# A change to a kernel

A Trainium2 kernel in raw Bass. Each change is traced through the code before it is run; then its result is given, and at the end why.

## The inputs

From the reference program:

~~~python
D_MODEL = 1024
BATCH = 1
SEQ = 256
DEPTH = 2
GRID_W = 64
CTX_LEN = 256
N_MIXERS = 3
EXPAND = 2
E_WIDTH = EXPAND * D_MODEL
HEAD_DIM = 128
N_Q_HEADS = E_WIDTH // HEAD_DIM
N_KV_HEADS = max(1, N_Q_HEADS // 4)
Q_PER_KV = N_Q_HEADS // N_KV_HEADS
KV_WIDTH = N_KV_HEADS * HEAD_DIM
WINDOW = 128
ATTN_BLOCK = 128
ROPE_THETA = 10000.0
S5_GROUP = 16
S5_GROUPS = E_WIDTH // S5_GROUP
S5_STATE = 64
S5_CHUNK = 128
HG_HEAD_DIM = 128
HG_HEADS = E_WIDTH // HG_HEAD_DIM
HG_CHUNK = 64
ATTN_IN = 2 * E_WIDTH + 2 * KV_WIDTH
S5_IN = 2 * E_WIDTH
HG_IN = 5 * E_WIDTH
NORM_EPS = 1e-5
NEG_INF = -1e30
A_GROUPS = 8
A_GROUP_DIM = 64
A_WIDTH = A_GROUPS * A_GROUP_DIM
A_CHUNK = 128
B_HEADS = 8
B_HEAD_DIM = 64
B_WIDTH = B_HEADS * B_HEAD_DIM
B_BRANCHES = ((128, 1), (512, 4), (2048, 16))
B_BLOCK = 128
C_HEADS = 4
C_DK = 128
C_DV = 256
C_GATE_RANK = 16
C_TAU = 16.0
C_CHUNK = 64
D_FF = 2816
CONV_W = 3
EPS = 1e-6
NEG = -1e30
N_EVEN = (DEPTH + 1) // 2
N_ODD = DEPTH // 2
def setup_inputs(seed=0):
    out = dict(first_inputs(seed))
    for name, value in second_inputs(seed + 1).items():
        if name != "x":
            out[name + "_2"] = value
    return out
def setup_inputs(seed=0):
    import zlib
    import numpy as np
    out = dict(_drawn_inputs(seed))
    spreads = {}
    factors = {'ctx': 8.0,
     'c_ctx': 4.273,
     'ada_b': 8.0,
     'attn_sink': 8.0,
     's5_w_in': 3.814,
     's5_lam_re': 64.0,
     's5_lam_im': 64.0,
     's5_log_step': 64.0,
     's5_b_re': 64.0,
     's5_b_im': 64.0,
     's5_c_re': 64.0,
     's5_c_im': 64.0,
     's5_d': 4.176,
     's5_glu_w': 8.0,
     's5_glu_b': 8.0,
     'ev_a_ln_g_2': 3.061,
     'ev_a_ln_b_2': 8.0,
     'ev_q_g_2': 7.619,
     'ev_k_g_2': 7.746,
     'ffn_conv_b_2': 6.837}
    for name, (base, spread) in spreads.items():
        noise = np.random.default_rng([zlib.crc32(name.encode()), seed]).standard_normal(out[name].shape)
        drawn = base * np.exp(spread * noise) if base else spread * noise
        out[name] = jnp.asarray(drawn.astype(out[name].dtype))
    for name, factor in factors.items():
        out[name] = (out[name] * factor).astype(out[name].dtype)
    return out
~~~

## The kernel

This version passes the check below. Parts that the changes do not touch are left out, as marked.

~~~python
from contextlib import ExitStack, contextmanager
import numpy as np
import concourse.bass as bass
from concourse import mybir
F32 = mybir.dt.float32
F32R = mybir.dt.float32r
I32 = mybir.dt.int32
ALU = mybir.AluOpType
ACT = mybir.ActivationFunctionType
AX = mybir.AxisListType.X
P = 128
DM = 1024
# ... lines 13 to 29 left out
class Chain:
    def __init__(self, eng, sem, passed=None):
        self.eng, self.sem, self.base, self.k, self.passed = eng, sem, 0, 0, passed
# ... lines 33 to 39 left out
    def loop(self, trips, per):
        start = self.base + self.k
        with self.eng.Fori(0, trips) as i:
# ... lines 43 to 46 left out
class Core:
    def __init__(self, nc, ctx, d):
        self.nc, self.d = nc, d
        sb = lambda name, shape: ctx.enter_context(nc.sbuf_tensor(f"resident_{name}", shape, F32))
# ... lines 51 to 58 left out
    def load(self, eng, slot, src):
        eng.dma_start(self.ring[:, slot, :], src).then_inc(self.landed[slot], 16)
# ... lines 61 to 75 left out
        def sb(s, n, shape, dt=F32):
            return s.ctx.enter_context(nc.sbuf_tensor(f"{name}_{n}", shape, dt))
        def ps(s, n, shape):
            return s.ctx.enter_context(nc.psum_tensor(f"{name}_{n}", shape, F32))
        def sem(s, n):
            s.sems.append(nc.alloc_semaphore(name=f"{name}_{n}"))
            return s.sems[-1]
# ... lines 83 to 85 left out
def prefetch(core, eng, units):
    for s in range(2):
        core.load(eng, s, units[s])
def stream_loads(core, sp, tiles, groups, halves, ntt, mm_done, half_used):
    if halves == 2:
        with sp.Fori(0, groups - 1) as i:
            sp.wait_ge(half_used, i + 1)
            core.load(sp, 0, tiles[i * 2 + 2])
            sp.wait_ge(mm_done, i * ntt + ntt)
            core.load(sp, 1, tiles[i * 2 + 3])
        return
    if groups > 3:
        with sp.Fori(0, (groups - 2) // 2) as i:
            for s in range(2):
                sp.wait_ge(mm_done, i * (2 * ntt) + (s + 1) * ntt)
                core.load(sp, s, tiles[i * 2 + 2 + s])
    for u in range(2 + (groups - 2) // 2 * 2, groups):
        sp.wait_ge(mm_done, (u - 1) * ntt)
        core.load(sp, u % 2, tiles[u])
def stream_products(core, pe, groups, halves, ntt, lhs, bank, mm_done, half_used, free, rows=P, after=None):
    def group(g, parity):
        for sem, n in free:
            pe.wait_ge(sem, g * n + 1)
        for h in range(halves):
            ub = parity * halves + h
            slot = ub % 2
            nth = (g * halves + h - slot) // 2 if isinstance(g, int) else None
            if nth is None:
                turn_tiles = halves
                pe.wait_ge(core.landed[slot], turn * (16 * turn_tiles) + 16 * (core.used[slot] + ub // 2 + 1))
            else:
                pe.wait_ge(core.landed[slot], 16 * (core.used[slot] + nth + 1))
# ... lines 118 to 126 left out
    if groups > 3:
        with pe.Fori(0, groups // 2) as turn:
# ... lines 129 to 137 left out
def stream_turns(eng, groups):
    def run(body):
        if groups > 3:
            with eng.Fori(0, groups // 2) as i:
# ... lines 142 to 150 left out
class Split:
    def __init__(self, core, ph, groups, halves, ntt, mm_done, src=None, lhs=None):
        self.core, self.groups, self.halves, self.ntt, self.mm_done, self.src = core, groups, halves, ntt, mm_done, src
        part = lambda name, shape: ph.sb(name, shape, F32R)
        self.w = [part("w_lead", [P, 2, HK, NW]), part("w_rest", [P, 2, HK, NW])]
        if src is not None:
            lhs = [part("x_lead", [P, halves * KT, ntt * P]), part("x_rest", [P, halves * KT, ntt * P])]
# ... lines 158 to 163 left out
    def loads(self, sp, tiles):
        n = self.groups * self.halves
        if n > 4:
            with sp.Fori(0, (n - 2) // 2) as i:
                for s in range(2):
                    sp.wait_ge(self.rest_made, i * 4 + 2 * (s + 1))
                    self.core.load(sp, s, tiles[i * 2 + 2 + s])
        for u in range(2 + (n - 2) // 2 * 2 if n > 4 else 2, n):
            sp.wait_ge(self.rest_made, 2 * (u - 1))
            self.core.load(sp, u % 2, tiles[u])
# ... lines 174 to 225 left out
    def turns(self, eng, ahead, body):
        looped = (self.groups - 2) // 2 if self.groups > 4 else 0
        if looped:
            with eng.Fori(0, looped) as i:
# ... lines 230 to 235 left out
    def products(self, pe, bank, free):
# ... lines 237 to 256 left out
        if looped:
            with pe.Fori(0, looped) as turn:
# ... lines 259 to 266 left out
def modulation(core, xc):
    nc, d = core.nc, core.d
    with phase(core, "ada") as ph:
# ... lines 270 to 279 left out
        ptab, qtab = ph.sb("ptab", [P, GD, 2, CH + 1]), ph.sb("qtab", [P, GD, 2 * CH])
# ... lines 281 to 338 left out
def modulated_transposes(core, name, layer, hT, xc, parts=None):
    nc = core.nc
    with phase(core, name) as ph:
        lead_made = ph.sem("lead_made")
        rest_made = ph.sem("rest_made")
        if parts is not None:
# ... lines 345 to 348 left out
        with ph.block() as block:
# ... lines 350 to 359 left out
            def _(act):
# ... lines 361 to 366 left out
                if parts is not None:
                    for h in range(2):
# ... lines 369 to 371 left out
                        nc.scalar.activation(parts[0][:, ks], hT[:, ks], ACT.Copy).then_inc(lead_made, 1)
            @block.vector
            def _(dve):
# ... lines 375 to 380 left out
                if parts is not None:
                    for h in range(2):
                        dve.wait_ge(lead_made, h + 1)
                        ks = slice(h * HK, (h + 1) * HK)
                        nc.vector.tensor_tensor(parts[1][:, ks], hT[:, ks], parts[0][:, ks].bitcast(F32), ALU.subtract).then_inc(rest_made, 1)
def attention_projection(core, hparts, q, kn, v, z):
    nc, d = core.nc, core.d
    with phase(core, "qkvz") as ph:
# ... lines 389 to 397 left out
        with ph.block() as block:
# ... lines 399 to 406 left out
            def _(act):
# ... lines 408 to 416 left out
                with act.Fori(0, 2) as i:
# ... lines 418 to 426 left out
            def _(dve):
# ... lines 428 to 431 left out
                def rotate(g, s, dst):
                    split.ahead_vector(dve, g, s)
                    for t in range(LT):
# ... lines 435 to 438 left out
                        nc.vector.tensor_tensor(straight[:, t, :].rearrange("p (h w) -> p h w", h=4), ps[s][t][:].rearrange("p (h w) -> p h w", h=4),
                                                cos[:, t, :].unsqueeze(1).to_broadcast([P, 4, P]), ALU.mult)
                        for b in range(2):
                            last = nc.vector.tensor_tensor(y4[:, :, :, b, :], x4[:, :, :, 1 - b, :],
                                                           tb(sin, b).unsqueeze(1).to_broadcast([P, 4, 2, 32]), ALU.mult)
# ... lines 444 to 460 left out
def attention(core, q, kn, v, z, kT, work, yzT):
    nc, d = core.nc, core.d
    SC = HD ** -0.5
    with phase(core, "attn") as ph:
# ... lines 465 to 489 left out
        def schedule(eng, chain, per, step):
            for i in (-1, 0, 1):
                step(i, i % 2)
            turns = (NH - 4) // 2
            loop = chain.loop(turns, per) if chain else eng.Fori(0, turns)
            with loop as n:
                for s in range(2):
                    step(n * 2 + 2 + s, s)
            for i in range(2 + 2 * turns, NH + 2):
                step(i, i % 2)
        def exists(i, shift=0):
            return not isinstance(i, int) or 0 <= i + shift < NH
        with ph.block() as block:
            @block.gpsimd
            def _(pool):
                heads = lambda h: nc.gpsimd.tensor_copy(qs.rearrange("p (t w) -> p t w", t=TT), q[:, :, bass.ts(h, HD)]).then_inc(qs_ready, 1)
                heads(0)
                with pool.Fori(0, NH - 1) as h:
# ... lines 508 to 510 left out
            def _(pe):
# ... lines 512 to 567 left out
                def step(i, s):
                    if exists(i, 1):
                        scores(i + 1)
                    if exists(i, -2):
                        turn_outputs(i - 2)
                    if exists(i):
                        turn_probabilities(i)
                    if exists(i, 2):
                        turn_queries(i + 2)
                    if exists(i, -1):
                        mix(i - 1, 1 - s)
                schedule(pe, None, 0, step)
            @block.scalar
            def _(act):
                act.dma_start(mask[:], d["attn_mask"][:]).then_inc(loads, 16)
                act.dma_start(sink[:], d["attn_sink"][0:1, :].to_broadcast([P, NH])).then_inc(loads, 16)
# ... lines 584 to 601 left out
                def step(i, s):
                    if exists(i, -2):
                        act.wait_ge(yz_turned, i)
                        nc.scalar.activation(yzT[:, i - 2, :], ps_t[:], ACT.Copy).then_inc(yzT_ready, 1)
                    if exists(i):
                        act.wait_ge(p_turned, i * 3 + 2)
                        act.wait_ge(pv_ready, i + 1)
                        nc.scalar.activation(pT[s][:, 0, :], ps_p[0][:], ACT.Copy).then_inc(pT_act, 1)
                    if exists(i, 2):
                        queries(i + 2)
                    if exists(i, 1):
                        exponentials(i + 1)
                act.wait_ge(q_turned, 1)
                nc.scalar.activation(qT[:], ps_t[:], ACT.Copy).then_inc(qT_ready, 1)
                schedule(act, None, 0, step)
            @block.vector
            def _(dve):
# ... lines 619 to 633 left out
                def step(i, s):
                    if exists(i):
                        dve.wait_ge(exp_ready, i + 1)
                        chain.run(nc.vector.tensor_tensor(tot[:], den[:], esk[:], ALU.add))
                        chain.run(nc.vector.reciprocal(rden[s][:], tot[:]))
                    if exists(i, 1):
                        maxima(i + 1)
                    if exists(i):
                        for b in (1, 2):
                            dve.wait_ge(p_turned, i * 3 + 2 + b)
                            if b == 1:
                                dve.wait_ge(pv_ready, i + 1)
                            nc.vector.tensor_copy(pT[s][:, b, :], ps_p[b][:]).then_inc(pT_dve, 1)
                    if exists(i, -1):
                        dve.wait_ge(pv_ready, i + 2)
                        dve.wait_ge(yz_turned, i)
                        for t in range(TT):
                            last = nc.vector.scalar_tensor_tensor(out=yz[:, t, :], in0=ps_y[:, t, :], scalar=rden[1 - s][:, t:t + 1],
                                                                  in1=z[:, t, bass.ts(i - 1, HD)], op0=ALU.mult, op1=ALU.mult)
                        last.then_inc(yz_ready, 1)
                schedule(dve, chain, 10, step)
# ... lines 655 to 665 left out
def residual_norm(core, name, layer, weights, tiles, xs, yzT, following):
    nc, d = core.nc, core.d
    n = len(xs)
    with phase(core, name) as ph:
# ... lines 670 to 681 left out
        with ph.block() as block:
# ... lines 683 to 690 left out
            def _(act):
                for r in rows:
                    act.dma_start(gate[:, r, :], d["mod"][layer:layer + 1, r, 2 * DM:3 * DM].to_broadcast([P, DM])).then_inc(rows_ready, 16)
                act.dma_start(g_row[:], d["ln_g"][layer:layer + 1, :].to_broadcast([P, DM])).then_inc(rows_ready, 16)
                act.dma_start(b_row[:], d["ln_b"][layer:layer + 1, :].to_broadcast([P, DM])).then_inc(rows_ready, 16)
# ... lines 696 to 719 left out
SG = 16
SN = E // SG
SS = 64
CH = 8
LC, CC = NL // CH, NC // CH
GD = 2 * SN
BG = 4
BD = 2 * BG
NB = SN // BG
# ... lines 729 to 776 left out
def s5_tables(core, ph, ptab, qtab, a8):
# ... lines 778 to 783 left out
    def on_scalar(act):
        act.dma_start(T["lr"][:], d["s5_lam_re"][:]).then_inc(loads, 16)
        act.dma_start(T["li"][:], d["s5_lam_im"][:]).then_inc(loads, 16)
        act.dma_start(T["dt"][:], d["s5_log_step"][:].to_broadcast([P, GD])).then_inc(loads, 16)
# ... lines 788 to 794 left out
    def on_vector(dve):
# ... lines 796 to 811 left out
        for part in (TP2, TP3):
            chain.run(v.scalar_tensor_tensor(out=V("r"), in0=V("k"), scalar=-part, in1=V("r"), op0=ALU.mult, op1=ALU.add))
# ... lines 814 to 837 left out
        for n in range(CH + 1):
            for r in range(2):
                k = n if r == 0 else CH - n
# ... lines 841 to 845 left out
            if n < CH:
# ... lines 847 to 852 left out
                for r in range(2):
                    i = n if r == 0 else CH - 1 - n
                    dst_r = qtab[:, :, i].rearrange("p (g r) -> p g r", r=2)[:, :, r]
                    dst_i = qtab[:, :, CH + i].rearrange("p (g r) -> p g r", r=2)[:, :, r]
# ... lines 857 to 870 left out
def s5_chunk_inputs(core, qtab, S, u8):
    nc, d = core.nc, core.d
    with phase(core, "s5a") as ph:
        def two(n, shape):
            return [ph.sb(f"{n}{s}", shape) for s in range(2)]
        bab = two("bab", [P, 2, BD, SG])
        uc = two("uc", [LC + CC, CH, BG * SG])
        uo = two("uo", [LC + CC, BG, P])
        ub = two("ub", [P, BG, LC + CC])
        w = two("w", [P, BD, P])
        wT = two("wT", [P, BD, P])
        parts = [[core.ring[:, s, m * BD * P:(m + 1) * BD * P].rearrange("p (g w) -> p g w", g=BD) for m in range(2)] for s in range(2)]
        ps_u = [ph.ps(f"ps_u{s}", [P, BG, LC + CC]) for s in range(2)]
        ps_w = [[ph.ps(f"ps_w{s}{i}", [P, BG, P]) for i in range(2)] for s in range(2)]
        ps_s = [ph.ps(f"ps_s{i}", [P, BD, LC + CC]) for i in range(2)]
# ... lines 886 to 888 left out
        cols = lambda b: bass.ts(b, BD)
        ident = core.ident
        spread_q = lambda b, part: qtab[:, cols(b), part * CH:(part + 1) * CH].unsqueeze(3).to_broadcast([P, BD, CH, SG])
        spread_b = lambda s, part: bab[s][:, part].unsqueeze(2).to_broadcast([P, BD, CH, SG])
        by_token = lambda m: m.rearrange("p g (i m) -> p g i m", i=CH)
        HB = NB // 2
        def steps(eng, step, lead):
            for b in range(-lead, 0):
                step(b, b % 2, None)
            with eng.Fori(0, HB - 1) as n:
                for s in range(2):
                    step(n * 2 + s, s, n)
            for b in (NB - 2, NB - 1):
                step(b, b % 2, HB - 1)
        def exists(b, shift):
            return not isinstance(b, int) or 0 <= b + shift < NB
        with ph.block() as block:
            @block.sync
            def _(sp):
                def loads(b, s):
                    sp.dma_start(bab[s][:], d["s5_bab"][b]).then_inc(b_landed[s], 16)
                    sp.dma_start(uc[s][:], d["u"].rearrange("(c i) n -> c i n", i=CH)[:, :, bass.ts(b, BG * SG)]).then_inc(u_landed[s], 16)
                for s in range(2):
                    loads(s, s)
                with sp.Fori(0, HB - 1) as n:
# ... lines 914 to 919 left out
                sp.wait_ge(w_made, NB + 2)
                prefetch(core, sp, d["s5_w_z"])
            @block.gpsimd
            def _(pool):
                with pool.Fori(0, HB) as n:
                    for s in range(2):
# ... lines 926 to 929 left out
                        nc.gpsimd.tensor_tensor(by_token(parts[s][1]), spread_q(b, 1), spread_b(s, 1), ALU.mult).then_inc(t2_made, 1)
            @block.vector
            def _(dve):
# ... lines 933 to 935 left out
                def weights(b, s, n):
                    dve.wait_ge(b_landed[s], n * 16 + 16)
                    dve.wait_ge(w_made, b + 1)
                    nc.vector.tensor_tensor(by_token(parts[s][0]), spread_q(b, 0), spread_b(s, 0), ALU.mult).then_inc(t1_made, 1)
# ... lines 940 to 943 left out
                    nc.vector.tensor_tensor(w[s][:], parts[s][0], parts[s][1], ALU.add).then_inc(w_made, 1)
                def step(b, s, n):
                    if exists(b, 2):
                        weights(b + 2, s, 0 if n is None else n + 1)
                    if exists(b, 0):
                        dve.wait_ge(s_made, b + 3)
                        by_dir = lambda r, steps: S[:, steps, cols(b)].rearrange("p s (g r) -> p g s r", r=2)[:, :, :, r]
                        of_dir = lambda r, chunks: ps_s[s][:].rearrange("p (g r) c -> p g r c", r=2)[:, :, r, chunks]
                        dve_copy(nc, by_dir(0, slice(CC, CC + LC)), of_dir(0, lat))
                        nc.vector.tensor_copy(by_dir(0, slice(0, CC)), of_dir(0, con))
                        nc.vector.tensor_copy(by_dir(1, slice(CC, CC + LC)), of_dir(1, lat)[:, :, ::-1])
                        nc.vector.tensor_copy(by_dir(1, slice(0, CC)), of_dir(1, con)[:, :, ::-1]).then_inc(s_kept, 1)
                steps(dve, step, 2)
            @block.scalar
            def _(act):
# ... lines 959 to 961 left out
                def order(b, s, n):
                    act.wait_ge(u_landed[s], n * 16 + 16)
                    act.wait_ge(turned, b + 1)
                    nc.scalar.activation(uo[s][:].rearrange("c g (i m) -> c g i m", i=CH)[:, :, ::-1, :],
                                         uc[s][:].rearrange("c i (g m) -> c g i m", g=BG), ACT.Copy).then_inc(u_ordered, 1)
                def step(b, s, n):
                    if exists(b, 2):
                        order(b + 2, s, 0 if n is None else n + 1)
                    if exists(b, 1):
                        act.wait_ge(turned, b + 4)
                        act.wait_ge(s_made, b + 2)
                        for i in range(2):
                            nc.scalar.activation(wT[1 - s][:, i * BG:(i + 1) * BG, :], ps_w[1 - s][i][:], ACT.Copy)
                        nc.scalar.activation(ub[1 - s][:], ps_u[1 - s][:], ACT.Copy).then_inc(wT_ready, 1)
                        for r, i in ((0, 0), (1, CH - 1)):
                            last = nc.scalar.activation(qtab[:, cols(b + 1), :].rearrange("p (g r) m -> p g r m", r=2)[:, :, r, :],
                                                        w[1 - s][:].rearrange("p (g r) m -> p g r m", r=2)[:, :, r, i * SG:(i + 1) * SG], ACT.Copy)
                        act.wait_ge(wT_ready, b + 4)
                        nc.scalar.activation(u8[:, bass.ts(b + 1, BG), :], ub[1 - s][:, :, 0:LC], ACT.Copy).then_inc(u_kept, 1)
                steps(act, step, 2)
            @block.tensor
            def _(pe):
                prime(pe, s_made, 2)
                prime(pe, turned, 2)
                def step(b, s, n):
                    if exists(b, 1):
                        pe.wait_ge(w_made, b + 4)
                        pe.wait_ge(u_ordered, b + 2)
                        pe.wait_ge(wT_ready, b + 2)
                        for c in range(BD):
                            nc.tensor.transpose(ps_w[1 - s][c // BG][:, c % BG, :], w[1 - s][:, c, :], ident[:])
                        for g in range(BG):
                            last = nc.tensor.transpose(ps_u[1 - s][:, g, :], uo[1 - s][:, g, :], ident[0:LC + CC, 0:LC + CC])
                        last.then_inc(turned, 1)
                    if exists(b, 0):
                        pe.wait_ge(wT_ready, b + 3)
                        pe.wait_ge(s_kept, b + 1)
                        for c in range(BD):
                            last = nc.tensor.matmul(ps_s[s][:, c, :], wT[s][:, c, :], ub[s][:, c // 2, :], start=True, stop=True)
                        last.then_inc(s_made, 1)
                steps(pe, step, 2)
def s5_carry(core, a8, S, hT):
    nc, d = core.nc, core.d
    CUT = (0, 112, 224, GD)
    with phase(core, "s5c") as ph:
        t1, t2 = ph.sb("t1", [P, GD]), ph.sb("t2", [P, GD])
        zb = [ph.sb(f"zb{s}", [P, LT, NW]) for s in range(2)]
        ps = [[ph.ps(f"ps{s}{t}", [P, NW]) for t in range(LT)] for s in range(2)]
        carried, pool_steps, pool_passed, mm_done, z_made = [ph.sem(n) for n in "carried pool_steps pool_passed mm_done z_made".split()]
        stored = [ph.sem(f"stored{s}") for s in range(2)]
        lo, hi = slice(0, SS), slice(SS, P)
        STEPS = CC + LC - 2
        G = E // NW
        with ph.block() as block:
            @block.vector
            def _(dve):
                ops = nc.vector
                a, b = slice(CUT[0], CUT[1]), slice(CUT[1], CUT[2])
                WORK = 10
                ops.memset(t2[:, b], 0.0).then_inc(carried, WORK)
                with dve.Fori(0, STEPS) as j:
                    def at(place, turn=0):
                        return j * WORK + ((turn + 1) * WORK + place + 1)
                    def times(c):
                        return [lambda: ops.tensor_tensor(t1[:, c], a8[:, 0, c], S[:, j, c], ALU.mult).then_inc(carried, 1),
                                lambda: ops.tensor_tensor(t2[lo, c], a8[hi, 1, c], S[hi, j, c], ALU.mult).then_inc(carried, 1),
                                lambda: ops.tensor_tensor(t2[hi, c], a8[lo, 1, c], S[lo, j, c], ALU.mult).then_inc(carried, 1)]
                    def add(c, t, step):
                        ops.tensor_tensor(S[:, step, c], S[:, step, c], t[:, c], ALU.add).then_inc(carried, 1)
                    a1, a2, a3 = times(a)
                    b1, b2, b3 = times(b)
                    dve.wait_ge(carried, at(7, -1))
                    a1()
                    a2()
                    dve.wait_ge(carried, at(9, -1))
                    add(b, t2, j)
                    dve.wait_ge(carried, at(0))
                    add(a, t1, j + 1)
                    a3()
                    dve.wait_ge(carried, at(2))
                    b1()
                    b2()
                    dve.wait_ge(carried, at(4))
                    add(a, t2, j + 1)
                    dve.wait_ge(carried, at(5))
                    add(b, t1, j + 1)
                    b3()
                dve.wait_ge(carried, STEPS * WORK + WORK)
                add_last = ops.tensor_tensor(S[:, STEPS, b], S[:, STEPS, b], t2[:, b], ALU.add)
                add_last.then_inc(carried, 1)
            @block.gpsimd
            def _(pool):
                chain = Chain(pool, pool_steps, pool_passed)
                c, ops = slice(CUT[2], CUT[3]), nc.gpsimd
                with chain.loop(STEPS, 5) as j:
                    chain.run(ops.tensor_tensor(t1[:, c], a8[:, 0, c], S[:, j, c], ALU.mult))
                    chain.run(ops.tensor_tensor(t2[lo, c], a8[hi, 1, c], S[hi, j, c], ALU.mult))
                    chain.run(ops.tensor_tensor(t2[hi, c], a8[lo, 1, c], S[lo, j, c], ALU.mult))
                    chain.run(ops.tensor_tensor(t1[:, c], t1[:, c], t2[:, c], ALU.add))
                    chain.run(ops.tensor_tensor(S[:, j + 1, c], S[:, j + 1, c], t1[:, c], ALU.add))
            @block.sync
            def _(sp):
                stream_loads(core, sp, d["s5_w_z"], G, 1, LT, mm_done, None)
                for g in range(G):
                    sp.wait_ge(z_made, LT + 1 + (g + 1) * LT)
                    sp.dma_start(d["z"].rearrange("(t p) n -> p t n", p=P)[:, :, g * NW:(g + 1) * NW], zb[g % 2][:]).then_inc(stored[g % 2], 16)
                for s in range(2):
                    sp.wait_ge(stored[s], 16 * G // 2)
            @block.scalar
            def _(act):
                prime(act, z_made, LT + 1)
                for g in range(G):
                    if g >= 2:
                        act.wait_ge(stored[g % 2], 16 * (g // 2))
                    for t in range(LT):
                        act.wait_ge(mm_done, g * LT + t + 1)
                        nc.scalar.activation(zb[g % 2][:, t, :], ps[g % 2][t][:], ACT.Silu).then_inc(z_made, 1)
            @block.tensor
            def _(pe):
                stream_products(core, pe, G, 1, LT, lambda k, t: hT[:, k, t * P:(t + 1) * P],
                                lambda s, t: ps[s][t], mm_done, None, [(z_made, LT)])
def s5_outputs(core, ptab, bbar, S, u8, feed):
    nc, d = core.nc, core.d
    W9 = (CH + 1) * SG
    EW = (2 * CH - 1) * SG
    NV = 4
# ... lines 1088 to 1094 stand in the diff
        yb = two("yb", [LC, CH, BG * SG])
        parts = [[core.ring[:, s, m * BD * W9:(m + 1) * BD * W9].rearrange("p (g m) -> p g m", g=BD) for m in range(2)] for s in range(2)]
        Em = [core.ring[0:SG, s, 2 * BD * W9:2 * BD * W9 + BG * EW].rearrange("p (g w) -> p g w", g=BG) for s in range(2)]
        ps_f = [ph.ps(f"ps_f{s}", [SG, BG, P]) for s in range(2)]
        ps_b = [ph.ps(f"ps_b{s}", [SG, BG, P]) for s in range(2)]
        ps_y = [ph.ps(f"ps_y{s}", [LC, BG, P]) for s in range(2)]
        lag0 = two("lag0", [SG, BG, SG])
# ... lines 1102 to 1116 stand in the diff
            with eng.Fori(0, TURNS) as n:
# ... lines 1118 to 1124 stand in the diff
            return not isinstance(b, int) or 0 <= b + shift < NB
# ... lines 1126 to 1139 stand in the diff
                    if exists(b, 2):
                        sp.wait_ge(E_stored[s], nth(n, k + 2) * 16 + 16)
                        sp.wait_ge(y_made, b + 3)
                        sp.dma_start(T[s][:], windows(s)).then_inc(T_landed[s], 16)
# ... lines 1144 to 1152 stand in the diff
                    sp.wait_ge(y_stored[s], 16 * (NB // 2 + 1))
                prefetch(core, sp, d["s5_glu_w"])
            @block.gpsimd
# ... lines 1156 to 1177 stand in the diff
                        pass
                    else:
                        dve.wait_ge(y_made, b - 1)
                    nc.vector.tensor_tensor(V[k % NV][:], parts[s][0], parts[s][1], ALU.add).then_inc(V_made, 1)
                def step(b, k, n):
                    if exists(b, 3):
                        make_v(b + 3, k + 3, n)
                    if exists(b, 2):
                        s = k % 2
                        dve.wait_ge(k_made, b + 3)
                        dve.wait_ge(e_back, b + 3)
                        mid = Em[s][:, :, EW // 2 - SG // 2:EW // 2 + SG // 2]
                        nc.vector.tensor_tensor(lag0[s][:], ps_f[s][:, :, 0:SG], feed[:, bass.ts(b + 2, BG), :], ALU.add).then_inc(lag0_made, 1)
                        nc.vector.tensor_copy(Em[s][:, :, P:EW], ps_f[s][:, :, SG:P])
                        dve.wait_ge(lag0_made, b + 3)
                        nc.vector.tensor_tensor(mid, mid, lag0[s][:], ALU.add).then_inc(e_made, 1)
                make_v(0, 0, 0)
                dve.wait_ge(feed_made, 1)
                steps(dve, step)
            @block.scalar
            def _(act):
                def copy_bbar(b, s):
                    act.wait_ge(k_made, b - 1) if not isinstance(b, int) or b >= 2 else None
                    nc.scalar.activation(bs[s][:], bbar[:, cols(b), :], ACT.Copy).then_inc(bs_ready, 1)
                def copy_states(b, s):
                    act.wait_ge(y_made, b + 1)
                    back = S[:, CC - 1:CC + LC - 1, cols(b)].rearrange("p c (g r) -> p g r c", r=2)
                    hd = hs[s][:].rearrange("p (g r) c -> p g r c", r=2)
                    nc.scalar.activation(hd[:, :, 0, :], back[:, :, 0, :], ACT.Copy)
                    nc.scalar.activation(hd[:, :, 1, ::-1], back[:, :, 1, :], ACT.Copy)
                    nc.scalar.activation(us[s][:], u8[:, bass.ts(b, BG), :], ACT.Copy).then_inc(hs_ready, 1)
                def step(b, k, n):
                    s = k % 2
                    if exists(b, 3):
                        copy_bbar(b + 3, 1 - s)
                    if exists(b, 1):
                        copy_states(b + 1, 1 - s)
                    if exists(b, 2):
                        act.wait_ge(k_made, b + 3)
                        act.wait_ge(E_stored[s], nth(n, k + 2) * 16)
                        nc.scalar.activation(Em[s][:, :, 0:P], ps_b[s][:], ACT.Copy).then_inc(e_back, 1)
                    if exists(b, 0):
                        act.wait_ge(y_made, b + 3)
                        act.wait_ge(y_stored[s], nth(n, k) * 16 + 16)
                        nc.scalar.activation(yb[s][:].rearrange("c t (g n) -> c g t n", g=BG),
                                             ps_y[s][:].rearrange("c g (t n) -> c g t n", t=CH), ACT.Copy).then_inc(yb_made, 1)
                prime(act, yb_made, 2)
                copy_bbar(0, 0)
                steps(act, step)
            @block.tensor
            def _(pe):
                prime(pe, y_made, 2)
                def step(b, k, n):
                    s = k % 2
                    if exists(b, 2):
                        v = V[(k + 2) % NV]
                        pe.wait_ge(V_made, b + 5)
                        pe.wait_ge(bs_ready, b + 3)
                        pe.wait_ge(e_made, b + 3)
                        for g in range(BG):
                            nc.tensor.matmul(ps_f[s][:, g, :], bs[s][:, 2 * g, :], v[:, 2 * g, 0:P], start=True, stop=True)
                            last = nc.tensor.matmul(ps_b[s][:, g, :], bs[s][:, 2 * g + 1, :], v[:, 2 * g + 1, SG:W9], start=True, stop=True)
                        last.then_inc(k_made, 1)
                    if exists(b, 0):
                        v = V[k % NV]
                        pe.wait_ge(T_landed[s], nth(n, k) * 16 + 16)
                        pe.wait_ge(hs_ready, b + 1)
                        pe.wait_ge(yb_made, b + 1)
                        for g in range(BG):
                            nc.tensor.matmul(ps_y[s][:, g, :], hs[s][:, 2 * g, :], v[:, 2 * g, SG:W9], start=True, stop=False)
                            nc.tensor.matmul(ps_y[s][:, g, :], hs[s][:, 2 * g + 1, :], v[:, 2 * g + 1, 0:P], start=False, stop=False)
                            last = nc.tensor.matmul(ps_y[s][:, g, :], us[s][:, g, :], T[s][:, g, :], start=False, stop=True)
                        last.then_inc(y_made, 1)
                steps(pe, step)
def turn_tiles(pe, nc, src, bank, ident, tiles, turned, freed):
    for f in range(tiles):
        if f >= 2:
            pe.wait_ge(freed, f - 1)
        for t in range(LT):
            last = nc.tensor.transpose(bank(f)[:, t * P:(t + 1) * P], src(t, f), ident)
        last.then_inc(turned, 1)
def s5_gate(core, yzT):
    nc, d = core.nc, core.d
    with phase(core, "glu") as ph:
# ... lines 1262 to 1273 left out
        with ph.block() as block:
            @block.sync
            def _(sp):
                sp.dma_start(y[:], d["y"].rearrange("(t p) n -> p t n", p=P)).then_inc(loads, 16)
                sp.dma_start(bias[:], d["s5_glu_b"].to_broadcast([P, E])).then_inc(gates_in, 16)
# ... lines 1279 to 1377 left out
def project(core, name, weights, tiles, hT, dst, funcs, following, extra=None):
    nc, d = core.nc, core.d
    with phase(core, name) as ph:
# ... lines 1381 to 1387 left out
        with ph.block() as block:
# ... lines 1389 to 1407 left out
            def _(act):
# ... lines 1409 to 1416 left out
                for func, n in funcs:
                    if n >= 4 and at % 2 == 0 and n % 2 == 0 and at + n < tiles:
                        with act.Fori(0, n // 2) as i:
# ... lines 1420 to 1454 left out
def gated_mlp(core, zz, mixT):
    nc, d = core.nc, core.d
    with phase(core, "mlp") as ph:
# ... lines 1458 to 1465 left out
        with ph.block() as block:
            @block.sync
            def _(sp):
                sp.dma_start(g_row[:], d["ev_a_ln_g"].to_broadcast([P, AW])).then_inc(loads, 16)
                sp.dma_start(b_row[:], d["ev_a_ln_b"].to_broadcast([P, AW])).then_inc(loads, 16)
# ... lines 1471 to 1474 left out
            def _(pool):
                pool.wait_ge(loads, 80)
                nc.gpsimd.tensor_tensor(wsT[:], wsT[:], tri[:].unsqueeze(1).to_broadcast([P, AG, P]), ALU.mult).then_inc(masked, 1)
# ... lines 1478 to 1516 left out
def dilated_attention(core, zz, mixT):
# ... lines 1518 to 1520 left out
    with phase(core, "dil") as ph:
# ... lines 1522 to 1539 left out
        with ph.block() as block:
            @block.sync
            def _(sp):
                sp.dma_start(gq[:], d["ev_q_g"].to_broadcast([P, BHD])).then_inc(loads, 16)
                sp.dma_start(gk[:], d["ev_k_g"].to_broadcast([P, BHD])).then_inc(loads, 16)
# ... lines 1545 to 1547 left out
            def _(dve):
# ... lines 1549 to 1555 left out
                for t in range(LT):
                    for n, (c0, g) in enumerate(((Q0, gq), (K0, gk))):
                        blk = zz[:, t, c0:c0 + BW].rearrange("p (h w) -> p h w", w=BHD)
                        chain.run(nc.vector.tensor_tensor(blk, blk, rs[:, t, n * BH:(n + 1) * BH].unsqueeze(2).to_broadcast([P, BH, BHD]), ALU.mult))
                        nc.vector.tensor_tensor(blk, blk, g[:].unsqueeze(1).to_broadcast([P, BH, BHD]), ALU.mult).then_inc(normed, 1)
# ... lines 1561 to 1646 left out
def gla(core, zz, gaT, mixT):
    nc, d = core.nc, core.d
    K0, V0, R0 = CK, 2 * CK, 2 * CK + CV
    with phase(core, "gla") as ph:
# ... lines 1651 to 1670 left out
        S = {n: ph.sem(n) for n in names}
        with ph.block() as block:
            @block.sync
            def _(sp):
                for dst, src in ((wa2[:], d["od_w_a2"]), (ba[:], d["od_b_a"].to_broadcast([P, CK])), (g_row[:], d["od_head_g"].to_broadcast([P, CDV])),
# ... lines 1676 to 1726 left out
            def _(dve):
# ... lines 1728 to 1755 left out
                for h in range(CHD):
# ... lines 1757 to 1761 left out
                    v.tensor_tensor(att[:, a], att[:, a], sums[:].unsqueeze(1).to_broadcast([P, LT, P]), ALU.mult).then_inc(S["att_done"], 1)
# ... lines 1763 to 1783 left out
                for t in range(LT):
                    ob = o[:, t, :].rearrange("p (h w) -> p h w", h=CHD)
                    chain.run(v.tensor_tensor(ob, ob, rs[:, t, :].unsqueeze(2).to_broadcast([P, CHD, CDV]), ALU.mult))
                    chain.run(v.tensor_tensor(ob, ob, g_row[:].unsqueeze(1).to_broadcast([P, CHD, CDV]), ALU.mult))
# ... lines 1788 to 1815 left out
def conv_ffn(core, name, layer, hT, following):
    nc, d = core.nc, core.d
    with phase(core, name) as ph:
# ... lines 1819 to 1839 left out
        with ph.block() as block:
            @block.sync
            def _(sp):
# ... lines 1843 to 1846 left out
                def turn(u, s):
                    sp.wait_ge(w_rest_made, u * 2 + 2)
                    core.load(sp, s, weights[u + 2])
                    sp.wait_ge(wd_rest_made, u + 1)
                    sp.dma_start(wd[s][:], down[u + 2]).then_inc(wd_landed[s], 16)
                with sp.Fori(0, (NU - 2) // 2) as i:
# ... lines 1853 to 1860 left out
            def _(pe):
# ... lines 1862 to 1887 left out
                with pe.Fori(0, HU) as i:
# ... lines 1889 to 1898 left out
            def _(act):
# ... lines 1900 to 1920 left out
                with act.Fori(0, NU // 2) as i:
# ... lines 1922 to 1977 left out
def build(nc, d, out, start=0):
    for name, shape in (("mod", [2, 2, 3 * DM]), ("u", [NTOK, E]), ("y", [NL, E]), ("z", [NL, E]), ("ptab", [P, GD, 2, CH + 1]),
                        ("qtab", [P, GD, 2 * CH]), ("a8", [P, 2, GD]), ("lags", [2, SG, BG, (2 * CH - 1) * SG])):
        d[name] = nc.dram_tensor(name + "_scratch", shape, F32, kind="Internal").ap()
    with ExitStack() as ctx:
        core = Core(nc, ctx, d)
# ... lines 1984 to 1986 left out
        with ExitStack() as first:
# ... lines 1988 to 2006 left out
            ptab, qtab = within(first, "ptab", [P, GD, 2, CH + 1]), within(first, "qtab", [P, GD, 2 * CH])
# ... lines 2008 to 2012 left out
            s5_outputs(core, ptab, qtab, S, u8, hT[0:SG, 0:E // NTOK, :].rearrange("m k (g n) -> m (k g) n", n=SG))
# ... lines 2014 to 2068 left out
def laid_out(i):
# ... lines 2070 to 2084 left out
    batched = lambda m: m.reshape(SS, NB, BD, SG).transpose(1, 0, 2, 3)
# ... lines 2086 to 2088 left out
    o["s5_bab"], o["s5_cab"] = both(b["b_re"], b["b_im"]), both(c["c_re"], c["c_im"])
# ... lines 2090 to 2123 left out
~~~

## The check

Each version is built for the chip and then run in the instruction-level simulator with its race detector on. The run must end, and the outputs must be finite and agree with the reference within bounds. A version can fail by a data race, a semaphore race, a deadlock, NaN or inf, wrong values, a read of memory that it has not written, or a refusal by the build. The simulator fills memory that was never written with NaN and refuses most reads of bytes that still belong to an earlier tile.

## Change 1, to the kernel above

~~~diff
--- before.py
+++ after.py
@@ -1088,7 +1088,7 @@
     with phase(core, "s5d") as ph:
         def two(n, shape):
             return [ph.sb(f"{n}{s}", shape) for s in range(2)]
-        cab = two("cab", [P, 2, BD, SG])
+        cab = [ph.sb(f"cab{s}", [P, 2, BD, SG]) for s in range(NV)]
         V = [ph.sb(f"V{s}", [P, BD, W9]) for s in range(NV)]
         bs, hs, us = two("bs", [P, BD, SG]), two("hs", [P, BD, LC]), two("us", [P, BG, LC])
         T = two("T", [P, BG, P])
@@ -1102,15 +1102,16 @@
         lag0_made, feed_in, feed_made = ph.sem("lag0_made"), ph.sem("feed_in"), ph.sem("feed_made")
         names = "v1_made v2_made V_made bs_ready hs_ready k_made e_back e_made y_made yb_made passed".split()
         v1_made, v2_made, V_made, bs_ready, hs_ready, k_made, e_back, e_made, y_made, yb_made, passed = [ph.sem(n) for n in names]
-        c_landed, E_stored, T_landed, y_stored = [[ph.sem(f"{n}{s}") for s in range(2)] for n in ("c_landed", "E_stored", "T_landed", "y_stored")]
+        c_landed = [ph.sem(f"c_landed{s}") for s in range(NV)]
+        E_stored, T_landed, y_stored = [[ph.sem(f"{n}{s}") for s in range(2)] for n in ("E_stored", "T_landed", "y_stored")]
         cols = lambda b: bass.ts(b, BD)
         spread_p = lambda b, part: ptab[:, cols(b), part, :].unsqueeze(3).to_broadcast([P, BD, CH + 1, SG])
-        spread_c = lambda s, part: cab[s][:, part].unsqueeze(2).to_broadcast([P, BD, CH + 1, SG])
+        spread_c = lambda k, part: cab[k][:, part].unsqueeze(2).to_broadcast([P, BD, CH + 1, SG])
         by_power = lambda m: m.rearrange("p g (i m) -> p g i m", i=CH + 1)
         lags_at = d["lags"]
         def windows(s):
             return bass.AP(tensor=lags_at.tensor, offset=lags_at.offset + s * SG * BG * EW, ap=[[SG, CH], [BG * EW, SG], [EW, BG], [1, P]])
-        TURNS = NB // NV - 1
+        TURNS = NB // NV - 2
         def steps(eng, step):
             for b in (-2, -1):
                 step(b, b % NV, -1)
@@ -1118,7 +1119,7 @@
                 for k in range(NV):
                     step(n * NV + k, k, n)
             for b in range(NV * TURNS, NB):
-                step(b, b % NV, TURNS)
+                step(b, b % NV, b // NV)
         def nth(n, k):
             return n * 2 + k // 2
         def exists(b, shift):
@@ -1126,14 +1127,14 @@
         with ph.block() as block:
             @block.sync
             def _(sp):
-                def load(b, s):
-                    sp.dma_start(cab[s][:], d["s5_cab"][b]).then_inc(c_landed[s], 16)
+                def load(b, k):
+                    sp.dma_start(cab[k][:], d["s5_cab"][b]).then_inc(c_landed[k], 16)
                 def step(b, k, n):
                     s = k % 2
-                    if exists(b, 4):
+                    if exists(b, 6):
                         sp.wait_ge(v1_made, b + 3)
                         sp.wait_ge(v2_made, b + 3)
-                        load(b + 4, s)
+                        load(b + 6, (k + 2) % NV)
                     if exists(b, 2):
                         sp.wait_ge(e_made, b + 5)
                         sp.dma_start(lags_at[s], Em[s]).then_inc(E_stored[s], 16)
@@ -1144,9 +1145,10 @@
                     if exists(b, 0):
                         sp.wait_ge(yb_made, b + 3)
                         sp.dma_start(d["y"].rearrange("(c t) n -> c t n", t=CH)[:, :, bass.ts(b, BG * SG)], yb[s][:]).then_inc(y_stored[s], 16)
+                for k in range(NV):
+                    load(k, k)
                 for s in range(2):
                     sp.sem_inc(y_stored[s], 16)
-                    load(s, s)
                 sp.dma_start(feed, d["s5_d"].to_broadcast([SG, E]).rearrange("m (g n) -> m g n", n=SG)).then_inc(feed_in, 16)
                 steps(sp, step)
                 for s in range(2):
@@ -1156,22 +1158,22 @@
             def _(pool):
                 pool.wait_ge(feed_in, 16)
                 nc.gpsimd.tensor_tensor(feed, feed, core.ident[0:SG, 0:SG].unsqueeze(1).to_broadcast([SG, SN, SG]), ALU.mult).then_inc(feed_made, 1)
-                with pool.Fori(0, NB // 2) as n:
-                    for s in range(2):
-                        b = n * 2 + s
-                        pool.wait_ge(c_landed[s], n * 16 + 16)
+                with pool.Fori(0, NB // NV) as n:
+                    for k in range(NV):
+                        b, s = n * NV + k, k % 2
+                        pool.wait_ge(c_landed[k], n * 16 + 16)
                         pool.wait_ge(V_made, b + 1)
                         pool.sem_inc(passed, 1)
-                        nc.gpsimd.tensor_tensor(by_power(parts[s][1]), spread_p(b, 1), spread_c(s, 1), ALU.mult).then_inc(v2_made, 1)
+                        nc.gpsimd.tensor_tensor(by_power(parts[s][1]), spread_p(b, 1), spread_c(k, 1), ALU.mult).then_inc(v2_made, 1)
             @block.vector
             def _(dve):
                 prime(dve, V_made, 2)
                 prime(dve, e_made, 2)
                 def make_v(b, k, n):
                     s = k % 2
-                    dve.wait_ge(c_landed[s], nth(n, k) * 16 + 16)
+                    dve.wait_ge(c_landed[k % NV], (n + k // NV) * 16 + 16)
                     dve.wait_ge(V_made, b + 1)
-                    nc.vector.tensor_tensor(by_power(parts[s][0]), spread_p(b, 0), spread_c(s, 0), ALU.mult).then_inc(v1_made, 1)
+                    nc.vector.tensor_tensor(by_power(parts[s][0]), spread_p(b, 0), spread_c(k % NV, 0), ALU.mult).then_inc(v1_made, 1)
                     dve.wait_ge(v1_made, b + 1)
                     dve.wait_ge(v2_made, b + 1)
                     if isinstance(b, int) and b < NV:
~~~

### Trace

1. The hunks in order:
   - `cab` goes from two to NV = 4 tiles of [P, 2, BD, SG].
   - `c_landed` goes from two to four semaphores; the other three pairs stay at two.
   - `spread_c` indexes `cab` by k.
   - `TURNS` drops from 7 to 6 (NB = 128/4 = 32).
   - The tail passes `b // NV` instead of `TURNS`.
   - SP loads item b + 6 into slot (k + 2) % NV, where it loaded b + 4 into s.
   - Four loads come first, ahead of the `sem_inc` of `y_stored`.
   - Pool runs 8 trips of 4 instead of 16 of 2.
   - DVE's `make_v` waits on `c_landed[k % NV]` at `(n + k // NV) * 16 + 16` and reads slot k % NV.

2. Space. One `cab` tile is 2·8·16·4 = 1024 bytes per partition, so growth is 2048 bytes. The printed parts of this phase are now cab 4 KiB, V 18, bs 1, hs 2, us 1, T 4, yb 4 and lag0 0.5, which is 34.5 KiB. By their indices S takes about 64 KiB, ptab 18, qtab 16, u8 16, a8 2 and hT about 16. The ring and other resident tiles are declared in left-out lines, so no total can be formed. The Trainium skill's SBUF page puts usable space at about 208 KiB per partition. The region looks well filled, and 2 KiB is a small addition. This remains a residual risk, not a finding.

3. Loop coverage. `steps` runs b = -2, -1, then n = 0..5 with k = 0..3 (b = 0..23), then b = 24..31. Could the symbolic loop load out of range, since `exists` answers true for a symbolic b? The last looped b is 23, and 23 + 6 = 29 < 32. With 7 turns it would have reached 33, so the shorter loop is needed. In the tail, b = 24 and 25 load 30 and 31, and b = 26 onwards fails `exists(b, 6)`. Items 0..3 come first, 4 and 5 from b = -2 and -1, 6..29 from the loop, 30 and 31 from the tail. All 32 are loaded once.

4. Slots of the loads. At b = -2, k = 2, so the slot is (2 + 2) % 4 = 0 for item 4. At b = -1, k = 3 gives slot 1 for item 5. At b = 0 item 6 goes to slot 2, at b = 23 (k = 3) item 29 goes to slot 1, and at b = 25 (k = 1) item 31 goes to slot 3. Every item x lands in x % 4, eight items per slot, so each `c_landed[k]` ends at 128.

5. Can a load overwrite a tile that is still being read? Item b + 6 replaces item b + 2. SP first does `sp.wait_ge(v1_made, b + 3)` and the same on `v2_made`. Neither is primed in the printed lines, and each counts one per item in order, so b + 3 means items 0..b + 2 have been read. For item 4 the value is 1, item 0 finished; for item 29 it is 26, item 25 finished; for item 31 it is 28, item 27 finished. Both readers, DVE and Pool, are covered exactly.

6. DVE's landing waits. `make_v(0, 0, 0)` waits slot 0 for 16. Step -2 calls make_v(1, 5, -1): slot 1, (-1 + 1)·16 + 16 = 16. Step -1 calls make_v(2, 6, -1): slot 2, 16. Step 0 calls make_v(3, 3, 0): slot 3, 16. Step 1 calls make_v(4, 4, 0): slot 0, 32, the second load there. A middle one, b = 13 (n = 3, k = 1), makes item 16: slot 0, 80, the fifth load. In the tail b = 25 makes 28: slot 0, (6 + 1)·16 + 16 = 128; b = 28 makes 31: slot 3, 128. All match x // 4 + 1 loads.

7. Pool's waits. Trip n, place k handles b = 4n + k, waits `c_landed[k]` for n·16 + 16, reads slot k, and writes `parts[s][1]` with s = k % 2 = b % 2. The last, n = 7 and k = 3, is b = 31 at 128. `passed` and `v2_made` still advance 32 times.

8. Could two loads on one semaphore fill each other's count? The skill's DMA page warns that two DMAs in flight sharing a semaphore may pass a wait early. The next load on a slot is issued only after `v1_made` and `v2_made` of the previous item, and both instructions come after their full-count wait. At most one load per semaphore is in flight; the four first loads use four semaphores. No such race is found.

9. The tail's other uses of n. Passing `b // NV` gives 6 for b = 24..27 and 7 for 28..31. `nth(6, 0)` = 12 = 24/2 and `nth(7, 3)` = 15 = 31 // 2, so E, T and y counts match as before. Had `TURNS` stayed there, b = 28 would have waited too low; it does not. `make_v`'s integer test `b < NV` sees 27 or more in the tail and takes the `y_made` wait.

10. Removed waits. SP no longer waits on v1/v2 at b = 26 and 27, which formerly loaded 30 and 31. The E store there still waits `e_made >= b + 5`, and the y store `yb_made >= b + 3`. At the end `y_stored` is waited for 16·17 before `prefetch`, and the last y needs the last product, which needs every V sum. Ring reuse stays ordered.

11. Deadlock. SP enters steps after the four loads, the `y_stored` increments and the feed load. Step -2 needs v1 and v2 at 1: DVE has item 0 landed and `V_made` primed to 2, and Pool has `feed_in`. Item 4, needed by DVE at step 1, is issued at SP's step -2. A middle load, item 16, goes out at SP's step 10, ahead of DVE's use at step 13. SP's v1/v2 thresholds are those of the earlier order, so no cycle appears.

12. Operands. `cab[k][:, part]` keeps its shape and broadcast, and slots are Python integers in every call. Register arithmetic is of the form already used in `nth`. Two more semaphores are added.

13. Weighing. The riskiest access is the load of b + 6 over item b + 2, closed by the `v1_made` and `v2_made` waits at b + 3. The counts on all four slots agree at start, middle and end. What is left is the unseen space total, with 2 KiB added. The forecast is a pass.

Verdict before the run: it passes the check (chance of passing: 85 in 100).

### Result

The version passed the check.

## Why change 1 passed

A near version failed with a data race:

~~~text
RaceCondition: Single-core race (core 0)
READ(s5d_T0) without proper synchronization with prior op WRITE(s5d_T0) that updates s5d_T_landed0 to 240, but this READ only waited on s5d_T_landed0 >= 224. The prior op is SDMA packets on HWDGE queue of SP (qSPDynamicHW) engines 0,1,2,3,4,5,6,7 (#229 on engine 0).
Prior Instruction I-4100 :  SP DMACopy wait:S[s5d_y_made]>=29 out=[dt.float32@s5d_T0_set:[[512, 128], [128, 4], [1, 128]]] in=[dt.float32@lags_scratch_set:[[16, 8], [240, 64], [1, 128]]] queue=qSPDynamicHW mode=Copy oob_is_err=True cce_op=AluOpType.bypass single_packet=False ant_dge_precooked=False  update:S[s5d_T_landed0]+=16
[cut]
~~~

From that version to this one:

~~~diff
--- before.py
+++ after.py
@@ -1120,5 +1120,5 @@
                     step(n * NV + k, k, n)
             for b in range(NV * TURNS, NB):
-                step(b, b % NV, TURNS)
+                step(b, b % NV, b // NV)
         def nth(n, k):
             return n * 2 + k // 2
~~~

The change cuts `TURNS` to 6, so the looped items end at b = 23 and the unrolled tail runs b = 24 to 31. That tail now spans two turns, and every count built on n must follow.

`step(b, b % NV, b // NV)` does this. n is 6 for b = 24 to 27 and 7 for b = 28 to 31, so at b = 28 the `T_landed[s]` wait is nth(7, 0) * 16 + 16 = 240, the fifteenth load of that slot.

The near version passes `TURNS`, so n stays 6 and the wait at b = 28 is 12 * 16 + 16 = 208. PE had already waited for 13 * 16 + 16 = 224 at b = 26, which is the 224 of the message. I-4100 waits for `s5d_y_made` >= 29, that is b + 3 at b = 26, and brings the window of item 28 to 240. The reader is cut from the message; it is likely the `us` by `T` matmul of item 28.

The deciding rule comes from the code and the message: a read must be ordered after the completion of the load it uses, which a wait for its full count shows. The Trainium skill's DMA page says likewise that only the full increment means the data has landed. The new `cab` slots hold by the `v1_made` and `v2_made` waits at b + 3.

On a chip. No chip run of this version is shown, and a pass in the simulator leaves that open.

The trace in hindsight. The forecast was right. Step 9 decided it: it tested the tail index and said that with `TURNS` left there b = 28 "would have waited too low", which the near run confirms. Steps 4 to 7 close the four slots.



Step 2 rested on left-out declarations; the pass settles that the build finds the space. Step 11 relied on the left-out body of `prime`, and the pass settles in the simulator that nothing hangs.

Step 9 left the `cab` side of that mistake unsaid: under the near version `make_v(31, 3, 6)` would wait for 112 where 128 is needed. The message names only `T`.

To carry over. When a loop over turns is shortened and its unrolled tail grows past one turn, recompute for each tail item every semaphore count built on the turn number, including those of buffers the change leaves alone.
